# A change to a kernel

A Trainium2 kernel in raw Bass. Each change is traced through the code before it is run; then its result is given, and at the end why.

## The inputs

From the reference program:

~~~python
D_MODEL = 1024
BATCH = 1
SEQ = 128
DEPTH = 1
DEC_BATCH = 1
DEC_SEQ = 1024
PAST_LEN = 128
GRID_W = 64
NH = 4
DK = 128
DV = 256
D_A = NH * DV
CHUNK = 64
POOL_WINDOWS = (2, 4, 8, 16)
POOL_GROUP = 128
D_POOL = POOL_GROUP * len(POOL_WINDOWS)
D_FF = 2816
CONV_W = 3
EPS = 1e-6
IN_SIZES = (NH * DK, NH * DK, D_A, D_A, 2 * NH, 2 * NH, D_POOL, D_MODEL, D_MODEL)
IN_COLS = int(sum(IN_SIZES))
IN_SPLIT_POINTS = [int(s) for s in np.cumsum(IN_SIZES)[:-1]]
kernel_name = 'bidir_mlstm_pool_hybrid_diffusion_step'
_drawn_inputs = setup_inputs
def setup_inputs(seed: int = 0) -> dict:
    key = jax.random.key(seed)
    ks = jax.random.split(key, 32)
    nrm = lambda kk, shape, s: jax.random.normal(kk, shape, jnp.float32) * s
    gain = lambda kk, shape: 1.0 + 0.05 * jax.random.normal(kk, shape, jnp.float32)
    b_i = -1.0 + 0.1 * jax.random.normal(ks[10], (DEPTH, 2 * NH), jnp.float32)
    b_f = jnp.linspace(3.0, 6.0, 2 * NH, dtype=jnp.float32)[None, :] + 0.1 * jax.random.normal(ks[11], (DEPTH, 2 * NH), jnp.float32)
    return {
        'x_prompt': nrm(ks[0], (BATCH, SEQ, D_MODEL), 1.0),
        'x_sample': nrm(ks[1], (DEC_BATCH, DEC_SEQ, D_MODEL), 1.0),
        'state_C': nrm(ks[2], (DEC_BATCH, DEPTH, 2, NH, DK, DV), DK ** -0.5),
        'state_n': nrm(ks[3], (DEC_BATCH, DEPTH, 2, NH, DK), DK ** -0.5),
        'state_m': nrm(ks[4], (DEC_BATCH, DEPTH, 2, NH), 0.5),
        'c': nrm(ks[5], (DEC_BATCH, D_MODEL), 1.0),
        'c_ctx': nrm(ks[6], (D_MODEL,), 1.0),
        'w_ada': nrm(ks[7], (DEPTH, D_MODEL, 6 * D_MODEL), 0.5 * D_MODEL ** -0.5),
        'b_ada': nrm(ks[8], (DEPTH, 6 * D_MODEL), 0.02),
        'g_pre_mix': gain(ks[9], (DEPTH, D_MODEL)),
        'g_post_mix': gain(ks[12], (DEPTH, D_MODEL)),
        'g_pre_ffn': gain(ks[13], (DEPTH, D_MODEL)),
        'g_post_ffn': gain(ks[14], (DEPTH, D_MODEL)),
        'w_in': nrm(ks[15], (DEPTH, D_MODEL, IN_COLS), D_MODEL ** -0.5),
        'b_gates': jnp.concatenate([b_i, b_f], axis=-1),
        'g_head': gain(ks[16], (DEPTH, NH, DV)),
        'w_pool': nrm(ks[17], (DEPTH, len(POOL_WINDOWS), POOL_GROUP, POOL_GROUP), POOL_GROUP ** -0.5),
        'pool_scale': 1.0 + 0.1 * jax.random.normal(ks[18], (DEPTH, D_POOL), jnp.float32),
        'w_br_a': nrm(ks[19], (DEPTH, D_A, D_MODEL), D_A ** -0.5),
        'w_br_b': nrm(ks[20], (DEPTH, D_POOL, D_MODEL), D_POOL ** -0.5),
        'w_out': nrm(ks[21], (DEPTH, D_MODEL, D_MODEL), D_MODEL ** -0.5),
        'w_up': nrm(ks[22], (DEPTH, D_MODEL, 2 * D_FF), D_MODEL ** -0.5),
        'conv_w': nrm(ks[23], (DEPTH, CONV_W, 2 * D_FF), CONV_W ** -0.5),
        'conv_b': nrm(ks[24], (DEPTH, 2 * D_FF), 0.02),
        'w_down': nrm(ks[25], (DEPTH, D_FF, D_MODEL), D_FF ** -0.5),
    }
def setup_inputs(seed=0):
    import zlib
    import numpy as np
    out = dict(_drawn_inputs(seed))
    spreads = {}
    factors = {'state_C': 8.0,
     'state_n': 8.0,
     'state_m': 8.0,
     'g_post_mix': 3.6,
     'g_pre_ffn': 2.813,
     'g_post_ffn': 3.944,
     'g_head': 6.949,
     'conv_b': 7.567,
     'pool_scale': 2.842}
    for name, (base, spread) in spreads.items():
        noise = np.random.default_rng([zlib.crc32(name.encode()), seed]).standard_normal(out[name].shape)
        drawn = base * np.exp(spread * noise) if base else spread * noise
        out[name] = __import__('jax').numpy.asarray(drawn.astype(out[name].dtype))
    for name, factor in factors.items():
        out[name] = (out[name] * factor).astype(out[name].dtype)
    return out
~~~

## The kernel

This version passes the check below. Parts that the changes do not touch are left out, as marked.

~~~python
import numpy as np
import concourse.bass as bass
from concourse import mybir
F32 = mybir.dt.float32
F32R = mybir.dt.float32r
BF16 = mybir.dt.bfloat16
ALU = mybir.AluOpType
ACT = mybir.ActivationFunctionType
P = 128
DM = 1024
KD = DM // P
CTX = 128
LAT = 1024
T = CTX + LAT
NT = T // P
# ... lines 16 to 18 left out
NH = 4
# ... lines 20 to 51 left out
    out[:, H_MASK + P:H_MASK + 2 * P] = np.where(s >= t, 0.0, NEG)
    for g, win in enumerate(WINDOWS):
        at = H_POOL + g * (ROW + CTX)
        for cols in (ROW, CTX):
            for c in range(cols):
                lo, hi = max(c - win // 2, 0), min(c + win // 2, cols)
                out[:, at + c] = np.float32(1.0) / np.float32(hi - lo)
            at += cols
    return out
def plan():
    rest = [("o", j) for j in range(8)] + [("ga", j) for j in range(8)] + [("gb", j) for j in range(8)]
    mains = [("gates", 0), ("q", 0), ("v", 0), ("v", 1)] + [("u", g) for g in range(4)]
    mains += [("k", 0)]
    seg_start = len(mains)
# ... lines 66 to 72 stand in the diff
        mains += seg
    return mains, seg_start
def build(nc, x_prompt, x_sample, state_C, state_n, state_m, c, c_ctx, w_ada, b_ada, g_pre_mix, g_post_mix,
          g_pre_ffn, g_post_ffn, w_in, b_gates, g_head, w_pool, pool_scale, w_br_a, w_br_b, w_out, w_up,
          conv_w, conv_b, w_down, consts, y_prompt, y_sample, new_C, new_n, new_m):
    mains, SEG = plan()
    NM = len(mains)
    POOL_SPLIT = {SEG + NT * (NH - 1) + 5 + n: groups for n, groups in enumerate(((0,), (1,), (2, 3)))}
    NORM_AT = {SEG + NT * (h + 1) + 1: h for h in range(NH - 1)}
    NORM_AT[NM - 1] = NH - 1
    RS = 3
    LS = 5
    GSLOTS = 3
    SEEN = (NT - 1) // 2
    HALF = SEEN + 1
    KV_BANK = (7, 4)
    ADA0 = 16
    AG = ADA0 * P // 512
    DVE_GROUP, PE_CELLS = 2, 2
    DVE_CELLS = KD - PE_CELLS
    ADA_PARTS = (1, 2, 2, 4)
    RU = 4
    RQ = 1 + TB
    S_BR = NM
    S_YA = S_BR + 8
# ... lines 98 to 100 left out
    for s in range(RU, NM):
        if (s == RU or s >= SEG) and s - 2 not in NORM_AT and ADA0 + len(ADA_AT) < 48:
# ... lines 103 to 107 left out
    for s in range(1, NM):
# ... lines 109 to 117 left out
    def pool_steps(m):
        groups = [mains[m - 2][1]] if m >= 2 and mains[m - 2][0] == "u" and m < SEG else []
        return groups + [mains[m - 1][1]] if m == SEG - 1 else groups
    VALUE_TILES = (((0,), (1, 2), (3, 4)), ((5,), (6, 7), (8,)))
    TURN_AT = {SEG + NT * (h + 1) + (5 if h < NH - 2 else 3) + j: (h, j) for h in range(NH - 1) for j in range(2)}
    HG = 2 * (NH - 1)
# ... lines 124 to 132 left out
    for m, (kind, idx) in enumerate(mains):
# ... lines 134 to 145 left out
    for j in range(2):
        use_of[("hm", 2 * (NH - 1) + j)] = len(uses)
# ... lines 148 to 156 left out
    def unit_done_q(s):
        return main_q(s, NB - 1) + 1
    def values_q(h):
        return unit_done_q(mains.index(("v", 2 * h + 1)))
    base = [(nc.sbuf_base + 63) // 64 * 64]
    def place(name, shape, dt=F32, at=None):
        size = int(np.prod(shape[1:])) * (2 if dt == BF16 else 4)
        off = base[0] if at is None else at
        if at is None:
            base[0] += (size + 31) // 32 * 32
        return nc.alloc_sbuf_tensor_at(name, shape, dt, offset=off)
# ... lines 168 to 170 left out
    condT = place("condT", [P, 2, KD])
    coefA1 = place("coefA1", [P, KD, 2])
    coefA2 = place("coefA2", [P, KD, 2])
    coefG = place("coefG", [P, 2, 2, KD])
    stat = place("stat", [P, 4, NT])
    hstat = place("hstat", [P, 2, NT])
    den_rec = place("den_rec", [P, 8])
    HH0 = base[0]
    H_hi = place("H_hi", [P, KD, T], F32R)
    H_lo = place("H_lo", [P, KD, T], F32R)
    ring_hi = place("ring_hi", [P, RS, 1024], F32R)
    ring_lo = place("ring_lo", [P, RS, 1024], F32R)
    raw = place("raw", [P, RS, 1024])
    R = base[0]
# ... lines 185 to 191 stand in the diff
            kT[i] = kT[0]
            VT0 = base[0]
            base[0] += 4 * T
        vaug[i] = place(f"vaug{i}", [P, NT, VW])
        if i == 0:
            SC0 = base[0]
            work = [place(f"work{j}", [P, T]) for j in range(2)]
        HM1 = base[0]
        hm[i] = place(f"hm{i}", [P, NT, DV])
    stage = [place(f"stage{i}", [P, T]) for i in range(2)]
    base_of_gates = base[0]
    kw_lo = place("kw_lo", [P, 2, P], F32R)
    GE = place("GE", [P, GSLOTS, 2, 2, P])
    Pt_hi = place("Pt_hi", [P, 2, P], F32R)
    v_hi = place("v_hi", [P, 2, VP], F32R, at=VT0)
    v_lo = place("v_lo", [P, 2, DV], F32R, at=VT0 + (8 * VP + 31) // 32 * 32)
    a_tok = place("a_tok", [P, NT, 2, NH])
    en_tok = place("en_tok", [P, NT, 2, NH])
    ST0 = base[0]
    Cst = place("Cst", [P, 2, VW])
    Cctx = place("Cctx", [P, 2, VW])
    AT0 = base[0]
# ... lines 214 to 218 left out
    part_hi = place("part_hi", [P, 2, P], F32R, at=base[0] - 2048 * SEEN + 1024)
    mod_row = place("mod_row", [1, 2 * P], at=base[0] - 2048 * SEEN + 1024)
    ada_part = place("ada_part", [P, 2, P])
    part_lo = place("part_lo", [P, 2, P], F32R, at=base[0] - 1024)
    mod_rows = place("mod_rows", [2 * ROWS, P], at=base[0] - 512)
    coef_rows = place("coef_rows", [32, P], at=base[0] - 1024)
# ... lines 225 to 227 left out
    assert base[0] <= nc.sbuf_usable_end, (base[0], nc.sbuf_usable_end)
# ... lines 229 to 253 left out
    pT_hi = place("pT_hi", [P, 4, T], F32R, at=R)
    pF = place("pF", [P, 4, T], at=SC0)
    pT_lo = place("pT_lo", [P, 4, T], F32R, at=SC0)
# ... lines 257 to 330 left out
    z_gates = nc.dram_tensor("z_gates", (2, NH, NT, 2, P), F32, kind="Internal").ap()
# ... lines 332 to 337 left out
    S = nc.alloc_semaphore
# ... lines 339 to 346 left out
    done0, evac0 = S("done0"), S("evac0")
# ... lines 348 to 357 left out
    att_scores, att_cached, att_exps, att_weights = S("att_scores"), S("att_cached"), S("att_exps"), S("att_weights")
# ... lines 359 to 362 left out
    pooled_in, pooled_hi_done, pooled_lo_done = S("pooled_in"), S("pooled_hi_done"), S("pooled_lo_done")
# ... lines 364 to 395 left out
    def unit_source(s):
        if s < NM:
            kind, idx = mains[s]
# ... lines 399 to 411 left out
    def stage_order():
        out = []
        for m, (kind, idx) in enumerate(mains):
# ... lines 415 to 420 left out
        return out + [("hm", 2 * NH - 2), ("hm", 2 * NH - 1)]
# ... lines 422 to 503 left out
    for n, (what, t) in enumerate([("half", t) for t in (1, 2, 3, 4, 0, 5, 6, 7, 8)] + [("rest", t) for t in (5, 6, 7, 8)]
                                  + [("root", t) for t in (5, 6, 7, 8)]
                                  + [(what, t) for t in LAST_TILES + (0,) for what in ("rest", "root")]):
        (root_of if what == "root" else stat_of)[what, t] = n + 1
    for n, (what, t) in enumerate([("half", t) for t in (1, 2, 3, 4, 0, 5, 6, 7, 8)] + [("rest", t) for t in (5, 6, 7, 8)]
                                  + [("rest", t) for t in LAST_TILES + (0,)]):
# ... lines 510 to 526 left out
    def gate_row_tiles(r, d):
        return Gt[r][32 * d:32 * d + NH, :].rearrange("p (t s) -> p t s", s=P)
    def evac_main(act, q0, dst, scale, after_first, last=0):
        for b in range(NB):
            act.wait_ge(done0, q0 + b + 1)
            act.activation(dst[:, b * BW:(b + 1) * BW], ps[:, b, 0:BW], ACT.Copy, scale=scale).then_inc(evac0, 1)
            if b == last:
                after_first()
    def free_slot(eng, s):
        if s < RS or s in (RU + 1, RU + 2):
            return
        if s - RS < S_BR:
            eng.wait_ge(done0, unit_done_q(s - RS + (s - RS < NM and mains[s - RS][0] == "v" and mains[s - RS][1] % 2 == 0)))
# ... lines 540 to 549 left out
    def quarter_tiles(eng, done, k, before, lo=0, hi=8):
# ... lines 551 to 563 left out
    with nc.Block() as block:
        @block.sync
        def _(sp):
# ... lines 567 to 603 left out
            for n, it in enumerate(raw_items):
# ... lines 605 to 620 left out
                if it[0] == "unit" and 0 <= it[1] - SEG < NT * NH:
                    gates_load(it[1] - SEG)
# ... lines 623 to 764 left out
            sp.wait_ge(new_state_stored, 16 * 4 * NH)
            sp.wait_ge(new_m_stored, 32)
        @block.gpsimd
        def _(pool):
# ... lines 769 to 790 left out
            for h in range(NH):
# ... lines 792 to 800 left out
                if h:
                    pool.wait_ge(evac0, values_q(min(h + 1, NH - 1)))
# ... lines 803 to 811 left out
                if h == NH - 1:
                    pool.wait_ge(evac0, 3 * use_of[("hm", 2 * (NH - 2) + 1)] + 3)
                    for g in range(4):
                        pool.wait_ge(*store_of[("pool", g)])
                        pool.dma_start(pF[:, g, :], Z["pool"][g]).then_inc(pooled_in, 16)
            for w, (what, d) in enumerate(loads):
                if w == 0:
                    pool.wait_ge(att_state, 2 * (NT * NH - 1))
                if w == 1:
                    pool.wait_ge(mod_rows_stored, 16 * ROWS)
                    pool.dma_start(mod_rows[:, :], z_mod.rearrange("a (c p) -> (a c) p", p=P)).then_inc(mod_rows_in, 16)
                    pool.wait_ge(att_outputs, 2 * NT * NH)
                    pool.wait_ge(att_state, 2 * NT * NH)
                    pool.wait_ge(new_state_stored, 16 * 4 * NH)
                pool.wait_ge(*store_of[(what, d)])
                if w >= LS:
                    last, e = loads[w - LS]
                    if last == "gb":
                        pool.wait_ge(evac1, NB * (e + 1))
                    elif last in ("o", "hm"):
                        pool.wait_ge(tile_used, HEAD_ORDER.index(e) + 1)
# ... lines 833 to 897 left out
        def _(pe):
            def take0(q):
                if q >= 3:
                    pe.wait_ge(evac0, q - 2)
            def mm3(out, whi, wlo, xhi, xlo, first, last):
                pe.matmul(out, whi, xhi, start=first, stop=False)
                pe.matmul(out, whi, xlo, start=False, stop=False)
                return pe.matmul(out, wlo, xhi, start=False, stop=last)
# ... lines 906 to 936 left out
            def ada_rows(g, k0=0, k1=KD, last=KD):
                if g == 3 and k0 == 0:
                    pe.wait_ge(row_read, 2)
                for k in range(k0, k1):
                    if k % (KD // ADA_PARTS[g]) == 0:
                        pe.wait_ge(ada_part_in(g, k), 16)
                    mm = pe.matmul(ps[0:2, ROW_BANK[g], :], condT[:, :, k], adaw[:, g, k, :], start=(k == 0), stop=(k == last - 1))
                if k1 == last:
# ... lines 945 to 1004 left out
                        if b or j:
                            mm = pe.matmul(out, H_hi[:, k, tok], vg0_lo[:, k, :], start=False, stop=(k == KD - 1))
                    if b == 0 and j == 0:
                        pe.wait_ge(lo_ready, 4)
                        for k in range(KD):
                            mm = pe.matmul(out, H_hi[:, k, tok], vg0_lo[:, k, :], start=False, stop=(k == KD - 1))
                    mm.then_inc(done0, 1)
            for b in range(NB):
                q = 3 * use_of["gates"] + b
                take0(q)
                pe.wait_ge(evac0, RQ * (b + 1))
                for j in range(TB):
                    mm = pe.transpose(ps[:, b, j * P:(j + 1) * P], gate_tok[:, b * TB + j, :], ident[:, :])
                mm.then_inc(done0, 1)
# ... lines 1019 to 1026 stand in the diff
                        pe.wait_ge(att_weights, NT * (h - 1) + HALF)
                        pe.wait_ge(att_cached, SEEN * h)
                if i >= 1:
                    pe.wait_ge(att_weights, NT * h + i)
                if i >= 2:
                    pe.wait_ge(att_cached, SEEN * h + i - 1)
                for d, cx in enumerate(step_tiles(i)):
                    if i or d == 0:
                        tok = slice(cx * P, (cx + 1) * P)
                        pe.matmul(ps[:, bank, d * P:(d + 1) * P], kT[v][:, tok], qT[v][:, tok], start=True, stop=True)
                        mm = pe.transpose(ps[:, bank, (2 + d) * P:(3 + d) * P], kT[v][:, tok], ident[:, :])
                mm.then_inc(att_scores, 1)
            def attention_values(h, i, d):
                e = h * 9 + i
                cx = 0 if i == 0 else (i, NT - i)[d]
                v = h % 2
                pe.wait_ge(att_weights, e + 1)
                if i == 0 and d == 0:
                    pe.wait_ge(evac0, values_q(h))
# ... lines 1046 to 1073 left out
            def turn(one, q0):
                for b in range(NB):
                    take0(q0 + b)
                    for j in range(TB):
                        mm = one(ps[:, b, j * P:(j + 1) * P], b * TB + j)
                    mm.then_inc(done0, 1)
            def hm_turn(h, j):
                pe.wait_ge(hscaled, h + 1)
                turn(lambda o, t: pe.transpose(o, hm[h % 2][:, t, j * P:(j + 1) * P], ident[:, :]),
                     3 * use_of[("hm", 2 * h + j)])
            for m, (kind, idx) in enumerate(mains):
                seg = m - SEG
                if m in TURN_AT:
                    hm_turn(*TURN_AT[m])
# ... lines 1088 to 1094 stand in the diff
                    ada_sum(ADA0)
                pe.wait_ge(lo_ready, m + 2 if kind == "v" and idx % 2 == 0 else m + 1)
                for b in range(NB):
                    take0(q0 + b)
                    if b == 2 and m > RU and m in ADA_AT:
                        pe.wait_ge(evac0, q0 + 1)
                    if kind == "v":
                        value_product(m, idx % 2, b).then_inc(done0, 1)
                    else:
                        block_product(ps[:, b, 0:BW], m, b, KD, H_hi, H_lo).then_inc(done0, 1)
# ... lines 1105 to 1110 stand in the diff
                    if m < NM - 1:
                        attention_values(seg // NT, seg % NT, 0)
                    attention_values(seg // NT, seg % NT, 1)
                for group in pool_steps(m):
                    if group == 0:
                        pe.wait_ge(small_in, 16 * 9)
                    pe.wait_ge(group_pooled, group + 2)
                    q1 = 3 * use_of[("pool", group)]
                    for b in range(NB):
                        take0(q1 + b)
                        pe.matmul(ps[:, b, 0:BW], wpool[:, group, :], mixed[group % 2][:, b * BW:(b + 1) * BW],
                                  start=True, stop=True).then_inc(done0, 1)
                if m == SEG - 3:
                    pe.wait_ge(gate_rows_ready, 1)
# ... lines 1125 to 1129 left out
            for d in range(KD):
                s = S_BR + d
                if d == 0:
                    pe.wait_ge(pooled_lo_done, 4)
                    pe.wait_ge(att_weights, NT * NH)
                pe.wait_ge(lo_ready, s + 1)
                for b in range(NB):
                    if b == NB - 1 and d == 0:
                        pe.wait_ge(att_outputs, 2 * NT * NH)
                    if d:
                        pe.wait_ge(evac1, 3 * (d - 1) + b + 1)
                    block_product(ps[:, 3 + b, 0:BW], s, b, 4, pT_hi, pT_lo).then_inc(done1, 1)
                if d in (1, 2):
                    hm_turn(NH - 1, d - 1)
# ... lines 1144 to 1163 left out
            def out_product(t):
# ... lines 1165 to 1173 left out
                for n, k in enumerate(order):
# ... lines 1175 to 1177 left out
                    for x, w, first, last in ((H_hi, whi, True, False), (H_hi, wlo, False, False), (H_lo, whi, False, True)):
                        for hb in range(2):
                            mm = pe.matmul(ps[:, bank + hb, :], x[:, k, tok], w[:, hb * 512:(hb + 1) * 512],
                                           start=(n == 0 and first), stop=(n == KD - 1 and last))
                    if t == NT - 1 and k == KD - 1:
                        mm.then_inc(ring_read, 1)
                    if t - 2 in NORM_AFTER:
                        second_norm(NORM_AFTER.index(t - 2), n)
# ... lines 1186 to 1240 left out
            def down_mm(bank, xhi, xlo, whi, wlo, first, last):
# ... lines 1242 to 1244 left out
                return pe.matmul(out, xlo, whi, start=False, stop=last)
            def down_tile(n, t):
                p, j = down_cell(n)
                d = n % DR
                if j == 0:
# ... lines 1250 to 1255 left out
                    elif p == 2:
                        pe.wait_ge(first_copied, TILE_ORDER.index(t) + 1)
# ... lines 1258 to 1301 left out
            def first_up(half, b):
                bank, done = ((0, done0), (3, done1))[half]
                r = (S_FF + half) % RS
                if b == 0:
                    pe.wait_ge(lo_ready, S_FF + half + 1)
                    pe.wait_ge(evac2, NT) if half else pe.wait_ge(evac0, Q_FF)
# ... lines 1308 to 1330 left out
        def _(act):
# ... lines 1332 to 1336 left out
            def hi_split(s):
# ... lines 1338 to 1343 left out
                act.activation(split_of(s)[0][:, 0:w], raw[:, n % RS, 0:w], ACT.Copy).then_inc(hi_ready, 1)
            def ff_hi(j):
# ... lines 1346 to 1354 left out
                act.activation(ring_hi[:, r, :], raw[:, n0 % RS, :], ACT.Copy).then_inc(hi_ready, 1)
# ... lines 1356 to 1369 left out
            def row_copy(n):
                act.wait_ge(row_done, n + 1)
                act.activation(ada_row[:, n, :], ps[0:2, ROW_BANK[n], :], ACT.Copy).then_inc(row_read, 1)
# ... lines 1373 to 1376 left out
            act.activation(vT[:, :], ps[:, 7, 0:NV], ACT.Copy).then_inc(vec_done, 1)
# ... lines 1378 to 1396 left out
            def query_evac(b):
                act.wait_ge(done0, RQ * b + 1)
                act.activation(qT[0][:, b * BW:(b + 1) * BW], ps[:, RQ * b % 3, 0:BW], ACT.Copy, scale=QSCALE).then_inc(evac0, 1)
            def value_evac(t):
# ... lines 1401 to 1404 left out
                act.activation(vaug[0][:, t, 0:DV], ps[:, q % 3, 0:DV], ACT.Copy)
                act.activation(gate_tok[:, t, :].rearrange("p (g c) -> p g c", c=32)[:, :, 0:4],
                               ps[:, q % 3, DV:DV + 16].rearrange("p (g c) -> p g c", c=4), ACT.Copy).then_inc(evac0, 1)
            def gate_evac(b):
# ... lines 1409 to 1413 left out
                act.activation(Gt[1][0:GR, tok], ps[64:64 + GR, b, 0:BW], ACT.Identity, bias=gbias[0:GR, 1:2]).then_inc(evac0, 1)
            def value_hi(j):
                n = raw_n(2 + j)
                act.wait_ge(landed[n % RS], 16 * (n // RS + 1))
                act.activation(value_part(j, "hi"), value_part(j, "raw"), ACT.Copy).then_inc(hi_ready, 1)
# ... lines 1419 to 1446 left out
            act.wait_ge(evac0, 3 * use_of["gates"] + NB)
# ... lines 1448 to 1455 left out
            def put(item, q_end):
                w = stage_no[item]
                act.wait_ge(evac0, q_end)
                act.dma_start(Z[item[0]][item[1]], stage[w % 2][:, :]).then_inc(stored[w % 2], 16)
            def evac_copy(q0, dst, scale=None, func=ACT.Copy):
                for b in range(NB):
# ... lines 1462 to 1467 left out
                    act.activation(out, src, func, **kw_).then_inc(evac0, 1)
# ... lines 1469 to 1474 left out
                w = load_of[(what, d)]
                act.wait_ge(tile_in[w % LS], 16 * (w // LS + 1))
                act.activation(tiles[:, w % LS, :], tiles[:, w % LS, :], ACT.Sigmoid).then_inc(sigmoids_done, 1)
            def value_rounding(h, i):
                v = h % 2
                if h == 0 and i == 0:
                    act.wait_ge(g_rows_stored, 32)
                    act.activation(v_hi[:, :, DV:VP], vaug[0][:, 0:2, DV:VW].to_broadcast([P, 2, VP - DV]), ACT.Copy)
                else:
                    act.wait_ge(att_values, 2 * (h * NT + i))
                if i == 0:
                    act.wait_ge(evac0, values_q(h))
                    act.activation(v_hi[:, 0, 0:DV], vaug[v][:, 0, 0:DV], ACT.Copy).then_inc(v_rounded, 1)
                else:
                    for d, cx in enumerate(step_tiles(i)):
                        ins = act.activation(v_hi[:, d, 0:DV], vaug[v][:, cx, 0:DV], ACT.Copy)
                    ins.then_inc(v_rounded, 1)
            def hm_norm(h):
                act.wait_ge(att_outputs, 18 * (h + 1))
                for t in range(NT):
                    if t:
                        act.wait_ge(head_squares, NT * h + t)
                    out = ps[:, 7, 0:DV] if h == NH - 1 else SC[:, SEEN - 1, 0:2, :].rearrange("p a b -> p (a b)")
                    act.activation(out, hm[h % 2][:, t, :], ACT.Square,
                                   accum_out=hstat[:, 0, t:t + 1]).then_inc(head_squares, 1)
            def hm_roots(h):
                act.wait_ge(head_roots, 2 * h + 1)
                act.activation(hstat[:, 1, :], hstat[:, 0, :], ACT.Sqrt).then_inc(head_roots, 1)
            for m, (kind, idx) in enumerate(mains):
                seg = m - SEG
                if m < RU:
                    continue
                if m in TURN_AT:
                    h, j = TURN_AT[m]
# ... lines 1509 to 1511 left out
                if seg >= 0:
                    value_rounding(seg // NT, seg % NT)
# ... lines 1514 to 1516 left out
                if m in ADA_AT:
# ... lines 1518 to 1522 left out
                    else:
                        if rows_by(m) > 1:
                            act.wait_ge(mod_rows_stored, 16 * (rows_by(m) - 1))
                        act.activation(mod_row[:, :], ps[0:1, 2, 0:2 * P], ACT.Copy)
                if m == SEG - 2:
                    act.wait_ge(gate_rows_ready, 1)
                    link(act.activation(Gt[7][0:GR, :], Gt[7][0:GR, :], ACT.Exp))
                    for d in range(2):
                        act.dma_start(z_gates[d, :, :, 1, :], gate_row_tiles(7, d)).then_inc(e_rows_stored, 16)
                def exps():
                    e = seg + 1
                    if m > RU and m in ADA_AT:
                        act.wait_ge(evac0, q0 + 1)
                        act.dma_start(z_mod[rows_by(m) - 1:rows_by(m), :], mod_row[:, :]).then_inc(mod_rows_stored, 16)
                    if 0 <= e < NT * NH:
                        act.wait_ge(gate_args, e + 1)
                        w = GE[:, e % GSLOTS, :, 0, :]
                        act.activation(w, w, ACT.Exp).then_inc(att_exps, 1)
# ... lines 1541 to 1546 stand in the diff
                elif kind == "u":
                    act.wait_ge(group_pooled, max(idx, 1))
                    for b in range(NB):
                        act.wait_ge(done0, q0 + b + 1)
                        lo = b * BW
                        if b == 0:
                            act.activation(padded[idx % 2][:, CTX_AT:CTX_AT + CTX], ps[:, b, 0:CTX], ACT.Copy)
                            lo = CTX
                        r0, nr = (lo - CTX) // ROW, ((b + 1) * BW - lo) // ROW
                        act.activation(latent_rows(padded[idx % 2], LAT_AT)[:, r0:r0 + nr, :],
                                       ps[:, b, lo - b * BW:BW].rearrange("p (r c) -> p r c", c=ROW), ACT.Copy).then_inc(evac0, 1)
                elif kind == "v":
                    if idx == 2:
                        act.wait_ge(new_m_stored, 32)
                        act.wait_ge(g_rows_stored, 32)
                        act.wait_ge(e_rows_stored, 32)
                    for b, own in enumerate(VALUE_TILES[idx % 2]):
                        act.wait_ge(done0, q0 + b + 1)
                        act.activation(vaug[idx // 2 % 2][:, own[0]:own[-1] + 1, 0:DV],
                                       ps[:, b, 0:len(own) * DV].rearrange("p (t c) -> p t c", c=DV), ACT.Copy).then_inc(evac0, 1)
# ... lines 1567 to 1574 left out
                if seg >= 0 and 1 <= seg % NT < HALF:
                    act.wait_ge(att_weights, seg + 1)
                    parts = 2 if seg % NT == 1 else 4
                    act.activation(SC[:, seg % NT - 1, 0:parts, :], ps[:, 3, 0:parts * P].rearrange("p (a b) -> p a b", b=P),
                                   ACT.Copy).then_inc(att_cached, 1)
                for group in pool_steps(m):
                    q1 = 3 * use_of[("pool", group)]
                    if group == 0:
                        act.wait_ge(gate_rows_ready, 1)
                    st = stage_slot(("pool", group))
                    evac_copy(q1, lambda b: stage[st][:, b * BW:(b + 1) * BW], scale=vT[:, V_PS + group:V_PS + group + 1],
                              func=ACT.Identity)
                    put(("pool", group), q1 + 3)
                if m == SEG - 1:
                    exps()
                if m == SEG - 3:
                    act.wait_ge(gate_cols_done, 1)
                    for src, dst, f, sc_ in ((3, a_tok, ACT.Copy, 1.0), (4, en_tok, ACT.Exp, -1.0)):
                        for d in range(2):
                            ins = act.activation(dst[:, :, d, :], ps[:, src, 0:NT * GR].rearrange("p (t r) -> p t r", r=GR)
                                                 [:, :, 32 * d:32 * d + NH], f, scale=sc_)
                    ins.then_inc(gate_cols_ready, 1)
                for g in POOL_SPLIT.get(m, ()):
                    act.wait_ge(pooled_in, 64)
                    act.activation(pT_hi[:, g, :], pF[:, g, :], ACT.Copy).then_inc(pooled_hi_done, 1)
                if m == NM - 1:
                    sig("gb", 0)
                if m in NORM_AT:
                    hm_norm(NORM_AT[m])
                    if m == NM - 1:
                        hm_roots(NORM_AT[m])
            for d in range(KD):
                if d < KD - 1:
                    hi_split(S_BR + d + 2)
                    sig("gb", d + 1)
                k = HEAD_ORDER[d]
                if k < HG:
                    w = load_of[("hm", k)]
                    act.wait_ge(tile_in[w % LS], 16 * (w // LS + 1))
                else:
                    w = load_of[("o", k)]
                    act.wait_ge(head_gated, k - HG + 1)
                act.activation(H_hi[:, k, :], tiles[:, w % LS, :], ACT.Copy).then_inc(head_hi_done, 1)
                if d + 1 < KD and HEAD_ORDER[d + 1] >= HG:
                    sig("o", HEAD_ORDER[d + 1])
                if d in (1, 2):
                    hm_evac(NH - 1, d - 1)
            hi_split(S_BR + KD + 1)
            act.wait_ge(rows_turned, 3)
            link(act.activation(coef_rows[:, :], ps[0:32, 6, 0:P], ACT.Copy))
# ... lines 1625 to 1629 left out
            for b in range(NB):
# ... lines 1631 to 1634 left out
                for k in range(KD):
                    act.activation(H_hi[:, k, tok], mixF[:, k, tok], ACT.Copy).then_inc(mix_hi_done, 1)
# ... lines 1637 to 1661 left out
            def up_hi_split(s, i):
# ... lines 1663 to 1682 left out
                act.activation(up_hi[i][:, :], src, ACT.Copy).then_inc(up_hi_done, 1)
            def quarter_split(k):
# ... lines 1685 to 1688 left out
                for name in ("T2", "T3", "T1", "T4"):
                    ins = act.activation(T_hi[name][:, k, :], T_full[name][:, k, :], ACT.Copy)
# ... lines 1691 to 1713 left out
            def hold(s):
# ... lines 1715 to 1717 left out
                act.activation(split_half(held["g1"][:, :]), pair_bank(SLOT_BANK[7 * s % 4]), ACT.Copy).then_inc(product_held, 1)
# ... lines 1719 to 1724 left out
            def down_split(n):
# ... lines 1726 to 1735 left out
                act.activation(B_hi[d][:, :], w_raw[d][:, :], ACT.Copy)
# ... lines 1737 to 1741 left out
                ins = act.activation(A_hi[d][:, :], src[:, :], ACT.Copy)
                if p in PLAIN_TOO:
                    if n == 2:
                        act.wait_ge(up_lo_done, 7 * NP)
                    ins = act.activation((fk_hi[j] if p == 0 else fc_hi[d])[:, :], f_raw[d][:, :], ACT.Copy)
                ins.then_inc(down_hi_done, 1)
                if 0 <= n - W12_AT < NC:
                    e = n - W12_AT
                    act.activation(W12_hi[e][:, :], X21[e][:, :], ACT.Copy)
# ... lines 1751 to 1803 left out
            def first_copies():
                for n, t in enumerate(TILE_ORDER):
                    act.wait_ge(done2, done_at[0, t])
                    act.activation(c12[:, t, :], ps[:, SET[0][t], :], ACT.Copy).then_inc(first_copied, 1)
                act.wait_ge(done2, done_at[0, "c"])
                act.activation(c0[0][:, :], ps[:, SET[1][0], :], ACT.Copy).then_inc(first_copied, 1)
# ... lines 1810 to 1817 left out
            def rest_squares(t):
                if t == 0:
                    act.wait_ge(done2, done_at[6, "c"])
                    sum_squares("rest", 0, ps[:, SET[1][0], :], stat)
                else:
                    act.wait_ge(evac2, summed_at[6, t - 1] if t < 5 else summed_at[5, t - 5])
                    sum_squares("rest", t, half_tile(t, 1 if t < 5 else 0), stat)
            def root(t):
                act.wait_ge(final_means, mean_of["rest", t])
# ... lines 1827 to 1852 left out
        def _(dve):
# ... lines 1854 to 1858 left out
            def sub_hi(out, full, hi):
                return dve.tensor_tensor(out, full, hi.bitcast(F32), ALU.subtract)
            def lo_split(s):
# ... lines 1862 to 1868 left out
                sub_hi(lo[:, 0:w], raw[:, n % RS, 0:w], hi[:, 0:w]).then_inc(lo_ready, 1)
            def ff_lo(j):
                n0, r = N_FF + j, (S_FF + j) % RS
                dve.wait_ge(hi_ready, S_FF + j)
                sub_hi(ring_lo[:, r, :], raw[:, n0 % RS, :], ring_hi[:, r, :]).then_inc(lo_ready, 1)
# ... lines 1874 to 1880 left out
            sub_hi(gate_lo, wgate[:, :, :], gate_hi).then_inc(lo_ready, 1)
# ... lines 1882 to 1919 left out
            def norm_split(n0, tile, slots, b, ks=range(KD), direct=True):
                for k in ks:
# ... lines 1922 to 1926 left out
                    sub_hi(H_lo[:, k, tok], tile[:, w % slots, :], H_hi[:, k, tok]).then_inc(h_split_done, 1)
            def value_lo(j):
                dve.wait_ge(hi_ready, 2 + j)
                sub_hi(value_part(j, "lo"), value_part(j, "raw"), value_part(j, "hi")).then_inc(lo_ready, 1)
# ... lines 1931 to 1979 left out
            def attention_weights(h, i):
# ... lines 1981 to 1984 left out
                if i < HALF:
                    dve.wait_ge(att_scores, HALF * h + i + 1)
# ... lines 1987 to 1990 left out
                if 1 <= i < HALF:
# ... lines 1992 to 1995 left out
                if i:
                    for d, cx in enumerate(step_tiles(i)):
                        ins = dve.tensor_tensor(qs[:, d, :], qT[v][:, cx * P:(cx + 1) * P], E[:, d, :], ALU.mult)
                for d in range(2 if i < NT - 1 else 0):
                    last = (1 - d) * (P - 1)
                    n = 2 if i == 0 else 2 + d if i < HALF else 3 - d
                    link(dve.tensor_scalar(kw_hi[:, d, :], part(n), W[:, d, last:last + 1], None, ALU.mult))
                    dve.scalar_tensor_tensor(out=kw_lo[:, d, :], in0=part(n), scalar=W[:, d, last:last + 1],
# ... lines 2004 to 2007 left out
                sub_hi(Pt_lo[:, :, :], Pt[:, :, :], Pt_hi[:, :, :])
                dve.wait_ge(v_rounded, e + 1)
                if i == 0:
                    ins = sub_hi(v_lo[:, 0, :], vaug[v][:, 0, 0:DV], v_hi[:, 0, 0:DV])
                else:
                    for d, cx in enumerate(step_tiles(i)):
                        ins = sub_hi(v_lo[:, d, :], vaug[v][:, cx, 0:DV], v_hi[:, d, 0:DV])
                ins.then_inc(att_weights, 1)
            def attention_outputs(h, i, d):
# ... lines 2017 to 2019 left out
                last = (1 - d) * (P - 1)
# ... lines 2021 to 2025 left out
                elif i < NT - 1:
                    dve.scalar_tensor_tensor(out=Cst[:, d, :], in0=Cst[:, d, :], scalar=GE[:, e % GSLOTS, d, 1, last:last + 1],
# ... lines 2028 to 2043 left out
            def ada_products(a):
# ... lines 2045 to 2047 left out
                for k in range(KD):
                    w = raw[:, n % RS, k * P:(k + 1) * P]
                    for cond in range(2):
                        done = 2 * DVE_CELLS + (2 * KD - 1) * (a - ADA0) + 2 * k + cond
                        part = ada_part[:, cond, :]
                        if k == 0:
                            ins = dve.tensor_scalar(part, w, condT[:, cond, k:k + 1], None, ALU.mult)
                        else:
                            dve.wait_ge(ada_mac, done - 1)
                            ins = dve.scalar_tensor_tensor(out=part, in0=w, scalar=condT[:, cond, k:k + 1], in1=part,
                                                           op0=ALU.mult, op1=ALU.add)
                        if k == KD - 1 and cond:
                            if a == ADA0:
                                ins.then_inc(ada_summed, 1)
                            else:
                                link(ins)
                                if a > ADA0 + 1:
                                    dve.wait_ge(mod_rows_stored, 16 * (a - ADA0 - 1))
                                link(dve.tensor_copy(part_hi[:, :, :], ada_part[:, :, :]))
                                sub_hi(part_lo[:, :, :], ada_part[:, :, :], part_hi[:, :, :]).then_inc(ada_summed, 1)
                        else:
                            ins.then_inc(ada_mac, 1)
            def head_turned(h, j):
                item = ("hm", 2 * h + j)
                st = stage[stage_no[item] % 2]
                dve.wait_ge(o_sigmoid, item[1] + 1)
                dve.wait_ge(evac0, 3 * use_of[item] + 3)
                dve.scalar_tensor_tensor(out=st[:, :], in0=st[:, :], scalar=vT[:, V_GH + item[1]:V_GH + item[1] + 1],
                                         in1=work[j][:, :], op0=ALU.mult, op1=ALU.mult).then_inc(head_staged, 1)
            def gate_branch_b(d):
                if d == 4:
                    dve.wait_ge(evac0, Q_P1)
                wb = load_of[("gb", d)] % LS
                dve.wait_ge(sigmoids_done, sigmoids.index(("gb", d)) + 1)
                for b in range(NB):
                    tok = slice(b * BW, (b + 1) * BW)
                    dve.wait_ge(done1, 3 * d + b + 1)
                    dve.tensor_tensor(mixF[:, d, tok], ps[:, 3 + b, 0:BW], tiles[:, wb, tok], ALU.mult).then_inc(evac1, 1)
            def head_scale(h):
# ... lines 2087 to 2093 left out
            def pool_group(g):
# ... lines 2095 to 2100 left out
                dve.wait_ge(evac0, 3 * use_of[("main", mains.index(("u", g)))] + 3)
# ... lines 2102 to 2115 left out
            for m, (kind, idx) in enumerate(mains):
                seg = m - SEG
                if m < RU:
                    continue
                if mains[m - 1][0] == "u":
                    pool_group(mains[m - 1][1])
                if RU < m < SEG:
                    lo_split(m + 2)
                if m == SEG - 1:
                    dve.wait_ge(gate_cols_ready, 1)
                    dve.wait_ge(new_m_stored, 32)
                    dve.wait_ge(e_rows_stored, 32)
                    dve.memset(vaug[0][:, :, DV:VW], 1.0)
                    dve.memset(vaug[1][:, :, DV:VW], 1.0)
                if seg == -1:
                    gate_arguments(0)
                    ada_products(ADA_AT[SEG])
                if seg >= 0:
                    h, i = seg // NT, seg % NT
                    if seg + 1 < NT * NH:
                        gate_arguments(seg + 1)
                    attention_weights(h, i)
                    if m in TURN_AT:
                        head_turned(*TURN_AT[m])
                    if not (kind == "v" and idx % 2):
                        lo_split(m + 2)
                    if m + 1 in ADA_AT:
                        ada_products(ADA_AT[m + 1])
                    if m - 1 in NORM_AT:
                        head_scale(NORM_AT[m - 1])
                    attention_outputs(h, i, 0)
                    attention_outputs(h, i, 1)
                if kind == "v" and idx % 2:
                    lo_split(m + 2)
                if seg >= 0:
                    for g in POOL_SPLIT.get(m, ()):
                        dve.wait_ge(pooled_hi_done, g + 1)
                        sub_hi(pT_lo[:, g, :], pF[:, g, :], pT_hi[:, g, :]).then_inc(pooled_lo_done, 1)
                    if m == NM - 1:
                        gate_branch_b(0)
                        head_scale(NORM_AT[m])
            def second_coef():
                dve.wait_ge(rows_turned, 2)
                at = ADA0 + 1
                link(dve.tensor_tensor(modT[:, at:48, :], ps[:, 6, P:P + 2 * ROWS].rearrange("p (a c) -> p a c", c=2),
                                       rows(V_BADA + at, ROWS), ALU.add))
                dve.scalar_tensor_tensor(out=coefA2[:, :, :], in0=modT[:, 32:40, :], scalar=1.0, in1=rows(V_GPF, KD),
                                         op0=ALU.add, op1=ALU.mult)
                for n, (mod, gain) in enumerate(((16, V_GQM), (40, V_GQF))):
                    ins = dve.tensor_tensor(coefG[:, n, :, :].rearrange("p c k -> p k c"), modT[:, mod:mod + KD, :],
                                            rows(gain, KD), ALU.mult)
                ins.then_inc(coef2, 1)
            for d in range(KD):
                if d == 4:
                    second_coef()
                k = HEAD_ORDER[d]
                wh = load_of[("o" if k >= HG else "hm", k)]
                if k >= HG:
                    dve.wait_ge(evac0, 3 * use_of[("hm", k)] + 3)
                    dve.wait_ge(sigmoids_done, sigmoids.index(("o", k)) + 1)
# ... lines 2176 to 2183 left out
                sub_hi(H_lo[:, k, :], tiles[:, wh % LS, :], H_hi[:, k, :]).then_inc(tile_used, 1)
            gate_branch_b(KD - 1)
            lo_split(S_BR + KD + 1)
            for d in range(KD):
# ... lines 2188 to 2190 left out
                dve.wait_ge(sigmoids_done, sigmoids.index(("ga", d)) + 1)
                for b in range(NB):
# ... lines 2193 to 2195 left out
                    dve.tensor_tensor(tiles[:, wa, tok], ps[:, b, 0:BW], tiles[:, wa, tok], ALU.mult).then_inc(evac0, 1)
                    dve.wait_ge(evac0, q)
                    ins = dve.tensor_tensor(mixF[:, d, tok], tiles[:, wa, tok], mixF[:, d, tok], ALU.add)
                    if d == KD - 1:
# ... lines 2200 to 2202 left out
                        for k in range(KD):
                            dve.wait_ge(mix_hi_done, b * KD + k + 1)
                            ins = sub_hi(H_lo[:, k, tok], mixF[:, k, tok], H_hi[:, k, tok])
# ... lines 2206 to 2235 left out
            def quarter_split(k):
                dve.wait_ge(quarter_hi, k + 1)
                for name in quarters:
                    ins = sub_hi(T_lo[name][:, k, :], T_full[name][:, k, :], T_hi[name][:, k, :])
# ... lines 2240 to 2275 left out
            def up_lo_split(s, i):
# ... lines 2277 to 2282 left out
                sub_hi(up_lo[i][:, :], src, up_hi[i][:, :]).then_inc(up_lo_done, 1)
            def output_sum(s, i, n, out, base):
# ... lines 2285 to 2289 left out
                dve.tensor_tensor(split_half(held[out][:, :]), split_half(held[base][:, :]),
# ... lines 2291 to 2308 left out
            def down_split(n):
# ... lines 2310 to 2326 left out
                sub_hi(B_lo[d][:, :], w_raw[d][:, :], B_hi[d][:, :])
                src = (X11[j], S3[n % 6], X12[j], X21[j], X11[j], X22[j], X12[j])[p]
                ins = sub_hi(A_lo[d][:, :], src[:, :], A_hi[d][:, :])
                if p == 0:
                    ins = sub_hi(fk_lo[j][:, :], f_raw[d][:, :], fk_hi[j][:, :])
                elif p in PLAIN_TOO:
                    ins = sub_hi(fc_lo[d][:, :], f_raw[d][:, :], fc_hi[d][:, :])
                ins.then_inc(down_ready, 1)
                if 0 < n - W12_AT <= NC:
                    e = n - W12_AT - 1
                    sub_hi(W12_lo[e][:, :], X21[e][:, :], W12_hi[e][:, :])
# ... lines 2338 to 2398 left out
            def product_sums(p, tiles=TILE_ORDER, part=0):
# ... lines 2400 to 2403 left out
                for t in tiles:
                    dve.wait_ge(done2, done_at[p, t])
                    q = ps[:, SET[p % 2][t], :]
                    if p == 1:
                        dve.wait_ge(first_copied, TILE_ORDER.index(t) + 1)
# ... lines 2409 to 2425 left out
            def mean(t):
                dve.wait_ge(final_roots, stat_of["rest", t])
# ... lines 2428 to 2436 left out
            def finish(t):
                i = X1_ORDER.index(t)
# ... lines 2439 to 2511 left out
~~~

## The check

Each version is built for the chip and then run in the instruction-level simulator with its race detector on. The run must end, and the outputs must be finite and agree with the reference within bounds. A version can fail by a data race, a semaphore race, a deadlock, NaN or inf, wrong values, a read of memory that it has not written, or a refusal by the build. The simulator fills memory that was never written with NaN and refuses most reads of bytes that still belong to an earlier tile. The race detector takes semaphore waits and drains, with what follows from them, as order. Queue order serves between TensorE's matmuls and transposes, except in the row-tile case below; on another engine it does not order a compute instruction's write after an earlier compute instruction's read, whatever the distance. It also counts as data races, when nothing orders them, two engines on one PSUM bank and 32-partition quadrant, reads included; two matmuls from different row tiles of one tiling mode into one bank and quadrant; and two Pool instructions in which different Q7 cores both read or both write the same 16 partitions, the cores being counted from each operand's start partition. A wait on an engine's compute instruction covers its earlier compute instructions. Most reads of SBUF or PSUM bytes last written under another tensor's name are refused, padding included.

## Change 1, to the kernel above

~~~diff
--- before.py
+++ after.py
@@ -66,7 +66,7 @@
     for h in range(NH):
         seg = []
         if h + 1 < NH:
-            seg += [("v", 2 * h + 2), ("v", 2 * h + 3), ("q", h + 1)] + rest[:4] + [("k", h + 1)] + rest[4:5]
+            seg += [("v", 2 * h + 2), ("v", 2 * h + 3)] + rest[:5] + [("k", h + 1), ("q", h + 1)]
             rest = rest[5:]
         else:
             seg += rest
@@ -185,7 +185,12 @@
     qT, kT, vaug, hm = [None, None], [None, None], [None, None], [None, None]
     for i in range(2):
         base_of_head1 = base[0]
-        qT[i] = place(f"qT{i}", [P, T])
+        if i == 0:
+            qT[i] = place("qT", [P, T])
+        else:
+            qT[i] = qT[0]
+            QT0 = base[0]
+            base[0] += 4 * T
         if i == 0:
             kT[i] = place("kT", [P, T])
         else:
@@ -1019,8 +1024,8 @@
             def attention_scores(h, i):
                 v, bank = h % 2, 3
                 if i == 0:
-                    mk = mains.index(("k", h))
-                    pe.wait_ge(evac0, unit_done_q(mk))
+                    last = max(mains.index(("k", h)), mains.index(("q", h)))
+                    pe.wait_ge(evac0, unit_done_q(last))
                     if h == 0:
                         pe.wait_ge(gate_cols_ready, 1)
                     else:
@@ -1088,7 +1093,7 @@
                 q0 = 3 * use_of[("main", m)]
                 if m < RU:
                     continue
-                if seg >= 0 and seg % NT < HALF:
+                if seg >= 0 and seg % NT < HALF and (seg % NT or seg == 0):
                     attention_scores(seg // NT, seg % NT)
                 take0(q0)
                 if m == RU:
@@ -1105,6 +1110,8 @@
                     if b == 0 and m > RU and m in ADA_AT:
                         take0(q0 + 2)
                         ada_sum(ADA_AT[m])
+                    if seg > 0 and seg % NT == 0 and b == 0:
+                        attention_scores(seg // NT, 0)
                     if m == NM - 1 and b == 1:
                         attention_values(NH - 1, NT - 1, 0)
                 if seg >= 0:
@@ -1541,6 +1548,8 @@
                     if m - 1 in NORM_AT:
                         hm_roots(NORM_AT[m - 1])
                 if kind == "q":
+                    if seg >= 0:
+                        act.wait_ge(att_weights, seg + 1)
                     evac_main(act, q0, qT[idx % 2], QSCALE, exps)
                 elif kind == "k":
                     evac_main(act, q0, kT[idx % 2], 1.0, (lambda: None) if m == SEG - 1 else exps)
~~~

### Trace

1. The diff, hunk by hunk.
- `plan()`: in each of the first three head segments q moves from offset 2 to offset 8. The five `rest` items go to offsets 2..6, and k stays at 7.
- Placement: `qT[1]` becomes `qT[0]`. The old 4*T bytes stay reserved as `QT0`, and the name `qT0` becomes `qT`.
- `attention_scores`: the i == 0 wait on `evac0` targets the later of k and q.
- PE loop: scores for step 0 of heads 1..3 leave the top of the loop.
- PE loop: they reappear after block b == 0 of the same main. PSUM bank 3 and `att_scores` are concerned.
- ACT q branch: a new wait `att_weights >= seg + 1` when seg >= 0.

2. Positions. `mains` starts with gates, q0, v0, v1, u0..u3, k0, so SEG = 9. Head 0's segment is v2, v3, five rest, k1, q1, which is 9 = NT entries. Heads 1 and 2 match. The last has 24 - 15 = 9 rest entries, so NM = 45. q1, q2 and q3 fall at seg 8, 17 and 26. Every v stays at its former offset, so `values_q` and the v-pair case in `free_slot` keep their meaning.

3. Space and names. `base[0] += 4 * T` adds 4608 bytes, exactly what `place("qT1", [P, T])` added (already a multiple of 32). Every later offset is unchanged and the total does not grow. No printed tensor is placed at `QT0`. `qT[1]` is the same object as `qT[0]`, so reads and writes carry one name. The hidden lines that name qT cannot be checked.

4. Does q1's evacuation overwrite head 0's q while it is still being read? The printed readers are the PE score matmul for i = 0..4 and DVE's `qs` multiply, `qT[v][:, cx * P:...]`, for i = 1..8. The last DVE read is in attention_weights(0, 8), at seg 8. That function ends with `ins.then_inc(att_weights, 1)`, which brings the count to 9. ACT at seg 8 waits for 9 before `evac_main`, and a wait on an instruction covers the earlier DVE ones. At seg 17 the wait is 18, after weights(1, 8); at seg 26 it is 27, after weights(2, 8). The count fits at all three trips.

5. PE readers. Scores(0, 4) are issued at seg 4, and ACT waits on `done0` for q1's block, a later PE instruction. The Trainium skill's TensorE page says matmuls start and complete in program order, so those reads are over. Whether the hidden part of `attention_values` reads qT is not printed. The printed DVE code forms `qs` for every i >= 1.

6. Can the new ACT wait close a cycle at seg 8? DVE's weights(0, 8) needs v_rounded >= 9. ACT issues value_rounding(0, 8) before the q branch, and that waits `att_values >= 16`, which step 7's values on PE give at the end of seg 7. It also needs exponentials for e = 8. These come from exps() at seg 7, inside k1's `evac_main`, with e = seg + 1 = 8. The delayed exps() at seg 8 produces e = 9, used only by step 9. Its gate arguments come from `gate_arguments(seg + 1)`, ahead of weights(0, 8) in DVE's list. Nothing DVE needs before reaching count 9 lies behind the wait.

7. The delayed exps() also stores `mod_row`. DVE's ada_products for m + 1 waits `16 * (a - ADA0 - 1)` on `mod_rows_stored`, possibly for the row stored at this very m. On DVE that call follows attention_weights(h, i), so count 9 is already posted when DVE blocks. ACT then evacuates block 0, runs exps() and starts the DMA. The row's own sum, `ada_sum` at seg 8, uses products made at seg 7. PE's b == 2 wait, `evac0 >= q0 + 1`, needs ACT's first evacuation, which is no longer held. There is no cycle.

8. New scores at seg 9 (v4). PE runs value_product block 0, then scores(1, 0). Block 0 needs lo_ready >= m + 2, meaning unit m + 1, which DVE splits at m - 1 through `lo_split(m + 2)`. That m - 1 is q, so the split stands before the outputs and does not depend on scores(1, 0). `take0(q0 + 2)` and ada_sum need earlier evacuations and products from seg 8. DVE may then wait in weights(1, 0) for att_scores >= 6, since HALF*1 + 0 + 1 = 6, while PE reaches the scores without help from DVE's seg 9. Heads 2 and 3 need 11 and 16 in the same way.

9. Is q complete before scores(1, 0) reads it? k1 is at m = 16 and q1 at m = 17. `last = max(...)` picks 17, and `unit_done_q(last)` covers its third evacuation. ACT evacuates in order, so kT is covered too. For head 0 the maximum is k0 at m = 8, later than q0 at m = 1, so the old wait stands. DVE's reads in head 1 follow att_scores, hence that wait.

10. PSUM bank 3 at the moved place. The waits `att_weights >= NT*(h-1) + HALF` (5, 14, 23) and `att_cached >= SEEN*h` (4, 8, 12) still precede the write. They cover DVE's bank reads up to step 4 and ACT's cache copies. Main blocks use banks 0..2. Block 0's accumulation is finished before the scores, so no open group shares a bank.

11. Did the old position protect vaug[0] from v4's evacuation at seg 9? DVE reads vaug[0] in `v_lo` up to weights(0, 8). ACT's value_rounding(1, 0) waits `att_values >= 18`. PE posts 18 only after attention_values(0, 8), which waits `att_weights >= 9`. This guard never used the scores' position.

12. Staging. Rest offsets 2..6 replace 3..6 and 8. Before TURN_AT seg 14 the stage count goes from 4+5+2 = 11 to 12, so slots swap parity. Slots are addressed by `stage_no[item] % 2`, built from `stage_order()` over mains. The neighbours at offsets 3, 4, 5 and 6 remain rest, so the two items before each turn are of the same kind. The o tiles for hm 0 and 1 are made in head 0, and those for 2..5 in heads 0 and 1, all ahead of their turns. The hidden stage loading cannot be tested further.

13. Rest at seg 11, where q stood. hm_roots(0) on ACT needs DVE's head_scale(0), which follows weights(1, 2). That needs exponentials for e = 11, from exps() at seg 10. Scores(1, 2) are at the top of PE's loop. The chain is the one q had at this offset.

14. Weighing. No fault was found on the printed lines. The riskiest new access is ACT's write of q(h+1) over the shared qT while DVE multiplies `qs` for step 8. `act.wait_ge(att_weights, seg + 1)` closes it, and the `evac0` wait on `last` closes the opposite direction. Hidden staging and qT uses remain a small risk. The forecast is a pass.

Verdict before the run: it passes the check (chance of passing: 88 in 100).

### Result

The version failed with a data race.

~~~text
RaceCondition: Single-core race (core 0)
WRITE(pT_hi_126) without proper synchronization with prior op READ(qT_64) which is DVE instruction #1498, but this WRITE is only synchronized with DVE instructions through #1494.
Prior Instruction I-19174 : DVE TensorTensor out=[dt.float32@qs_86_set+128:[[256, 128], [1, 128]]] in=[dt.float32@qT_64_set+512:[[1152, 128], [1, 128]], dt.float32@GE_75_set+1408:[[1536, 128], [1, 128]]] op=AluOpType.mult 
Current Instruction I-14584 : ACT Activation wait:S[pooled_in]>=64 out=[dt.float32r@pT_hi_126_set:[[4608, 128], [1, 1152]]] in=[dt.float32@pF_127_set:[[4608, 128], [1, 1152]], 0, 1, 0] func=ActivationFunctionType.Copy  update:S[pooled_hi_done]++1
~~~

## Trying a fix

ACT writes `pT_hi` group 0, 1152 columns from offset 0, while DVE still reads `qT`. `pT_hi` is placed at `R`, where the first `qT` also starts. The DVE read decodes to d = 1: `qT` +512 is tile 4, so i = 5, and `GE` +1408 is slot 2, which fits e = 32. `POOL_SPLIT` gives group 0 to that same seg, 32. Before the change head 3 read `qT1`, and the bytes at `R` were dead. The line `qT[i] = qT[0]` makes head 3 read them through step 8. A repair can hold group 0 until `att_weights` reaches 36. A wait at seg 32 alone would deadlock, because ACT still owes the value roundings of steps 6 to 8. All four splits therefore move to the last main, which keeps the `g + 1` counts. Group 1 over `kT` was already late enough.

~~~diff
--- before.py
+++ after.py
@@ -78,5 +78,5 @@
     mains, SEG = plan()
     NM = len(mains)
-    POOL_SPLIT = {SEG + NT * (NH - 1) + 5 + n: groups for n, groups in enumerate(((0,), (1,), (2, 3)))}
+    POOL_SPLIT = {NM - 1: (0, 1, 2, 3)}
     NORM_AT = {SEG + NT * (h + 1) + 1: h for h in range(NH - 1)}
     NORM_AT[NM - 1] = NH - 1
@@ -1605,4 +1605,5 @@
                     ins.then_inc(gate_cols_ready, 1)
                 for g in POOL_SPLIT.get(m, ()):
+                    act.wait_ge(att_weights, NT * NH)
                     act.wait_ge(pooled_in, 64)
                     act.activation(pT_hi[:, g, :], pF[:, g, :], ACT.Copy).then_inc(pooled_hi_done, 1)
~~~

At the last main ACT has already rounded the values of step 8, so DVE can post count 36 without anything behind the new wait. DVE takes the low parts after its last outputs, and PE still waits for `pooled_lo_done` 4 before the branch product. No space changes. The remaining risk is a left-out line that relies on the earlier splits, or another left-out overlay on the shared `qT`. Both look unlikely, so a pass is expected. Chance of passing: 83 in 100.

The patched version passed the check.

The run confirms that moving the splits to the last main, behind `att_weights` 36, removes the reported race with the shared `qT` kept; the patched version was not run on a chip. It cures the fault but orders more than needed: groups 1 to 3, which do not lie on `qT`, wait for `att_weights` 36 as well and move from segs 33 and 34 to seg 35. The move and the added wait were not tested apart.

## Why change 1 failed

The deciding rule, from the check, is that a write needs a wait that covers another engine's earlier read. At seg 32 none of ACT's printed waits covers the q reads of step 5. `pooled_in` counts DMAs. value_rounding's `att_values` wait, 2 × 32 = 64, reaches back to the weights of step 4 of head 3. The `gate_args` wait in `exps()`, whose call for this kind of main is left out, asks for 34 at this seg, and DVE posts that in gate_arguments(33), ahead of weights(3, 5).

In the earlier kernel head 2 was the last to read `qT[0]`. The reads in weights(2, 8) were covered by value_rounding(3, 0), which waits for `att_values` 54 well before seg 32. PE posts that count only after `att_weights` 27.

A chip would be harmed (not run). weights(3, 6) needs `v_rounded` >= 34, which ACT's in-order queue issues after the write, so steps 7 and 8 read pooled data as q.

The trace in hindsight. Step 3 fell short: "No printed tensor is placed at `QT0`" agrees with the printed lines, but it looked only at the vacated bytes. It took for granted that the kept buffer had no other tenant, though `pT_hi = place("pT_hi", [P, 4, T], F32R, at=R)` is printed and the diff shows qT as the first placement of the loop after `R = base[0]`.

Step 4 then stopped at seg 26, the last write of q, and never compared head 3's reads at segs 28 to 35 with later writers of those bytes. `POOL_SPLIT`, the ACT loop with only `act.wait_ge(pooled_in, 64)`, and the `qs` line were enough to find seg 32 before the run. Step 14 consequently ranked the q evacuation as the riskiest write and put the remaining risk on hidden lines. The orderings in steps 4 to 10 were not what failed, and the patched version leaves them as they were.

To carry over. When two alternating buffers are merged into one, list every tensor placed by offset over the kept buffer as well as the freed one. Compare the accesses to each such tensor with all the readers and writers that the merged buffer now has; here the new last reader, the last head's final step, was the one missed.
